# A change to a kernel

A Trainium2 kernel in raw Bass. Each change is traced through the code before it is run; then its result is given, and at the end why.

## The inputs

From the reference program:

~~~python
D_MODEL = 2048
BATCH = 1
SEQ = 256
DEPTH = 1
DEC_BATCH = 8
DEC_SEQ = 4
PAST_LEN = 256
PAGE_SIZE = 128
GDN_HEADS = 8
GDN_DK = 128
GDN_DV = 128
GDN_CONV = 4
GDN_CHUNK = 64
GDN_QK_W = GDN_HEADS * GDN_DK
GDN_V_W = GDN_HEADS * GDN_DV
DSA_HEADS = 8
DSA_KV_HEADS = 2
DSA_HEAD_DIM = 128
IDX_HEADS = 8
IDX_DIM = 64
IDX_SCALE = IDX_HEADS ** -0.5 * IDX_DIM ** -0.5
DSA_TOPK = 256
Q_BLOCK = 128
ROPE_THETA = 500000.0
ROPE_FRACTION = 4
D_FF = 5632
FFN_CONV = 3
NORM_EPS = 1e-6
kernel_name = "hybrid_gdn_dsa_convffn_decode_step"
~~~

The reference program's inputs, by name, type and shape:

~~~text
x_prompt: float32 [1, 256, 2048]
x_sample: float32 [8, 4, 2048]
c_prompt: float32 [1, 2048]
c_sample: float32 [8, 2048]
cache_k: float32 [1, 20, 128, 2, 128]
cache_v: float32 [1, 20, 128, 2, 128]
cache_idx_k: float32 [1, 20, 128, 64]
page_table: int32 [8, 2]
state_gdn: float32 [1, 8, 8, 128, 128]
state_gdn_conv: float32 [1, 8, 3, 3072]
state_ffn_conv: float32 [1, 8, 2, 11264]
w_ada: float32 [1, 2048, 12288]
b_ada: float32 [1, 12288]
g_norm1: float32 [1, 2048]
w_in: float32 [1, 2048, 10328]
w_gdn_conv: float32 [1, 4, 3072]
a_log: float32 [1, 8]
dt_bias: float32 [1, 8]
g_gdn_norm: float32 [1, 128]
w_gdn_out: float32 [1, 1024, 2048]
w_dsa_out: float32 [1, 1024, 2048]
w_o: float32 [1, 2048, 2048]
g_norm2: float32 [1, 2048]
w_up: float32 [1, 2048, 11264]
w_ffn_conv: float32 [1, 3, 11264]
b_ffn_conv: float32 [1, 11264]
w_down: float32 [1, 5632, 2048]
g_final: float32 [2048]
~~~

## The kernel

This version passes the check below. Parts that the changes do not touch are left out, as marked.

~~~python
from contextlib import ExitStack
import numpy as np
import concourse.bass as bass
from concourse import mybir
P = 128
D_MODEL, SEQ, DB, TS = 2048, 256, 8, 4
PAGE, PAST, NPOOL = 128, 256, 20
H, DK, CONV = 8, 128, 4
QH, KV, HD = 8, 2, 128
IH, ID = 8, 64
D_FF, FCONV = 5632, 3
ROPE_THETA, EPS = 500000.0, 1e-6
# ... lines 13 to 23 stand in the diff
NCH = FT // FC
LV = 7
L_S = PAST + TS
# ... lines 27 to 31 left out
V_BADA = 0
V_G1 = V_BADA + 6 * KT
V_G2 = V_G1 + KT
V_GF = V_G2 + KT
V_WC = V_GF + KT
V_WF = V_WC + CONV * QKV_T
# ... lines 38 to 55 stand in the diff
    c = {}
    c["ident"] = np.eye(P, dtype=f)
    c["ones"] = np.ones((P, P), f)
# ... lines 59 to 107 left out
def decoder_step(nc, A, O):
    f32, f32r, i32 = mybir.dt.float32, mybir.dt.float32r, mybir.dt.int32
    ALU, ACT, AX = mybir.AluOpType, mybir.ActivationFunctionType, mybir.AxisListType
    ds = bass.ds
    ctx = ExitStack()
    with ctx:
        base0 = ((nc.sbuf_base + 31) // 32) * 32
        class Place:
            def __init__(self, at):
                self.at = at
            def take(self, name, shape, dt=f32):
                size = 4 * int(np.prod(shape[1:]))
                t = nc.alloc_sbuf_tensor_at(name, shape, dt, offset=self.at)
                self.at += (size + 31) // 32 * 32
                return t
        fixed = Place(base0)
# ... lines 124 to 126 left out
        for name, size in CONST_SIZE.items():
            cv[name] = consts[:, off:off + size]
            off += size
        ident, ones = cv["ident"], cv["ones"]
# ... lines 131 to 135 left out
        causal = cv["causal"].rearrange("p (c k) -> p c k", c=2)
# ... lines 137 to 152 stand in the diff
        og_p = Place(rest_at)
# ... lines 154 to 156 left out
        qkv = pl.take("qkv", [P, QKV_T, N])
        z = pl.take("z", [P, Z_T, N])
        dsa_at = pl.at
# ... lines 160 to 165 stand in the diff
        cst = ip.take("cst", [P, QKV_T, HI_S + NS])
        cpt = ip.take("cpt", [P, QKV_T, CONV - 1])
# ... lines 168 to 173 left out
        np_ = Place(qkv_at)
        sq = np_.take("sq", [P, 2, N])
# ... lines 176 to 181 stand in the diff
        sqb = gp.take("sqb", [P, 2, N])
        nrm = gp.take("nrm", [P, 2, N])
        qk = gp.take("qk", [P, 2, N])
        rows_m = gp.take("rows_m", [H, 3, N])
        br = gp.take("br", [P, 3, N])
        e_p = gp.take("e_p", [P, 2, P])
# ... lines 188 to 202 stand in the diff
        r_s = gq.take("r_s", [NS, P])
        u_p = gq.take("u_p", [P, P])
# ... lines 205 to 215 left out
        dp = Place(ring_at)
        v_c = dp.take("v_c", [P, DB, PAST // PAGE, KV * HD])
        dq_ = Place(qkv_at)
        do_hi = dq_.take("do_hi", [P, QH, N], f32r)
# ... lines 220 to 227 stand in the diff
        wk_s = dr.take("wk_s", [NS, L_S])
        iw_t = dr.take("iw_t", [P, 2, IH])
# ... lines 230 to 232 left out
        assert dr.at <= rest_at, (dr.at, rest_at)
        dt_ = Place(tail_at)
# ... lines 235 to 242 stand in the diff
        q_m = dt2.take("q_m", [P, DB, NS])
# ... lines 244 to 273 left out
        bank = [ctx.enter_context(nc.psum_tensor(f"bank{i}", [P, 512], f32)) for i in range(8)]
        def sem(name):
# ... lines 276 to 282 stand in the diff
        const_in, x_in, x_back, out_done = sem("const_in"), sem("x_in"), sem("x_back"), sem("out_done")
        c_ready = sem("c_ready")
        sq_ready, sq_used, ssq_ready, rs_ready = sem("sq_ready"), sem("sq_used"), sem("ssq_ready"), sem("rs_ready")
        h_t, h_hi_ready, h_lo_ready = sem("h_t"), sem("h_hi_ready"), sem("h_lo_ready")
        conv_y, conv_used = sem("conv_y"), sem("conv_used")
        small_done = sem("small_done")
        row_dve, row_act, row_tr, row_end = sem("row_dve"), sem("row_act"), sem("row_tr"), sem("row_end")
        G = {n: sem("gdn_" + n) for n in (
            "sq ssq rowm bc nrm br qk gram kt e d t1 t1t x xs dt t kss ra rt rs u us kend qkd sa S1 ks rb sb o osq "
            "oss on sin spout ssout dve act").split()}
        X = {n: sem("dsa_" + n) for n in (
            "load rot rotd vt vtd iqm idx rel acc newk topk q rotq s m p pn pt ptm pts o on ot end outd ikn").split()}
        g_sig, mix_done = sem("g_sig"), sem("mix_done")
        x_done = sem("x_done")
        sil_done, act_ready, down_done = sem("sil_done"), sem("act_ready"), sem("down_done")
        y_ready = sem("y_ready")
        used = [0] * 4
        gbase = {}
        for name, groups, sets in (("ada1", 2 * KT // CT, 2), ("qkv", QKV_T // CT, 2), ("z", Z_T // CT, 2),
# ... lines 302 to 304 left out
            gbase[name] = list(used)
            for s_ in range(sets):
# ... lines 307 to 331 stand in the diff
            sp.wait_ge(G["spout"], 16 * H)
            sp.wait_ge(G["ssout"], 16 * H)
        @block.gpsimd
        def _(pool):
            for r in range(RAW):
                pool.sem_inc(raw_free[r], 1)
            pool.sem_inc(ring_free, RING)
# ... lines 339 to 351 stand in the diff
                        pool.wait_ge(h_hi_ready, i * 2 + base + s_ + 1)
                        k = i * 2 + s_
                        nc.gpsimd.tensor_tensor(h_lo[:, ds(k, 1), :].rearrange("p k n -> p (k n)"), hf[:, s_, :],
                                                h_hi[:, ds(k, 1), :].rearrange("p k n -> p (k n)").bitcast(f32),
                                                ALU.subtract).then_inc(h_lo_ready, 1)
            def run(name, first, count, per):
# ... lines 358 to 370 stand in the diff
            act.sem_inc(conv_used, 2)
# ... lines 372 to 378 stand in the diff
            act.dma_start(ptab[:, :], A["ptab"]).then_inc(X["load"], 16)
            def hi(name, j, i=0, per=0):
# ... lines 381 to 393 stand in the diff
                act.wait_ge(ssq_ready, n + 1)
                A_(rsb[:, :], bank[7][:, 0:N], ACT.Ln, bias=eps_c, scale=1.0 / D_MODEL)
                act.drain()
                A_(rsb[:, :], rsb[:, :], ACT.Exp, scale=-0.5).then_inc(rs_ready, 1)
            def h_round(base):
                with act.Fori(0, KT // 2) as i:
                    for s_ in range(2):
                        act.wait_ge(h_t, i * 2 + base + s_ + 1)
                        A_(h_hi[:, ds(i * 2 + s_, 1), :].rearrange("p k n -> p (k n)"), hf[:, s_, :],
                           ACT.Copy).then_inc(h_hi_ready, 1)
# ... lines 404 to 407 left out
            act.dma_start(cst[:, :, 0:HI_S], A["gdn_hist"].rearrange("p (t n) -> p t n", t=QKV_T)).then_inc(const_in, 16)
            LA = 2
# ... lines 410 to 462 left out
            act.dma_start(O["gdn_tail_s"].rearrange("p (t n) -> p t n", t=QKV_T), cst[:, :, HI_S + NS - HI_S:]).then_inc(out_done, 16)
            act.dma_start(O["gdn_tail_p"], cpt[:, :, :].rearrange("p t n -> p (t n)")).then_inc(out_done, 16)
            def g_load(h):
                act.dma_start(st_in[:, :, :].rearrange("p b n -> p (b n)"),
                              A["state"][ds(h, 1), :, :].rearrange("h p n -> (h p) n")).then_inc(G["sin"], 16)
            g_load(0)
            act.wait_ge(out_done, 32)
# ... lines 470 to 475 stand in the diff
                act.drain()
                A_(nrm[:, :, :], nrm[:, :, :], ACT.Exp, scale=-0.5).then_inc(G["nrm"], 1)
                act.wait_ge(G["bc"], h + 1)
                for m in range(3):
                    last = A_(br[:, m, :], bank[4 + m][:, 0:N], ACT.Copy)
                last.then_inc(G["br"], 1)
# ... lines 482 to 484 left out
                for l in range(1, LV):
                    act.wait_ge(G["x"], h * (LV - 1) + l)
# ... lines 487 to 492 stand in the diff
                        A_(r_s[:, :], bank[6][0:NS, P:2 * P], ACT.Copy)
                    A_(r_p[:, :], bank[6][:, 0:P], ACT.Copy).then_inc(G["rs"], 1)
                    act.wait_ge(G["u"], h * 2 + c + 1)
# ... lines 496 to 501 stand in the diff
                              st_out[:, :, :].rearrange("p b n -> p (b n)")).then_inc(G["ssout"], 16)
# ... lines 503 to 511 left out
            with ExitStack() as rs_:
                act.wait_ge(X["load"], 16)
                for b in range(DB):
                    for g in range(PAST // PAGE):
                        pid = act.value_load(ptab[0:1, 2 * b + g:2 * b + g + 1], min_val=0, max_val=NPOOL - 1)
                        act.dma_start(kt_c[:, b, :, PAGE * g:PAGE * (g + 1)],
                                      A["ck"][ds(pid, 1), :, :].rearrange("s p (k n) -> (s p) k n", k=KV)).then_inc(X["load"], 16)
# ... lines 519 to 523 left out
            act.dma_start(O["k"], dsa[:, QH:QH + KV, :].rearrange("p k n -> p (k n)")).then_inc(out_done, 16)
            act.dma_start(O["v"], dsa[:, QH + KV:QH + 2 * KV, :].rearrange("p k n -> p (k n)")).then_inc(out_done, 16)
# ... lines 526 to 531 left out
            A_(iw_s[:, :], bank[6][0:NS, 2 * IH:3 * IH], ACT.Copy, scale=IDX_SCALE).then_inc(X["vtd"], 1)
            for n in range(3 * IH):
# ... lines 534 to 538 left out
                else:
                    A_(rel[0:NS, n % 2, :], bank[2 + n % 2][0:NS, 0:L_S], ACT.Relu).then_inc(X["rel"], 1)
# ... lines 541 to 553 stand in the diff
                act.wait_ge(mix_done, i * 2 + g0 + 1)
                for c in range(CT):
                    last = A_(sg[:, which, c, :], bank[2 * bs + c][:, 0:N], ACT.Sigmoid)
                last.then_inc(g_sig, 1)
# ... lines 558 to 560 left out
            act.wait_ge(X["end"], QH)
# ... lines 562 to 575 left out
            bs, cnt = grp("out", 4, 4 * (KT // CT) - 1)
# ... lines 577 to 587 left out
            def ffn_silu(c0, q0, i):
                for c in range(CT):
                    t = i * FC + c0 + c
                    act.wait_ge(conv_y, QKV_T + i * FC + c0 + c + 1)
                    A_(fsil[:, c, :], fy[:, c, :], ACT.Silu,
                       bias=vec[:, ds(t + V_BF, 1)]).then_inc(sil_done, 1)
# ... lines 594 to 603 left out
            with act.Fori(0, NCH - 1) as i:
# ... lines 605 to 607 left out
                for j in range(4, 20):
                    hi("ffn", 16 + LA + j, i, 24)
# ... lines 610 to 616 stand in the diff
            act.dma_start(O["ffn_tail_p"], fpt[:, :, :].rearrange("p t n -> p (t n)")).then_inc(out_done, 16)
            norm_stats(2)
        @block.vector
        def _(dve):
            V = nc.vector
            T_, S_, STT, CP = V.tensor_tensor, V.tensor_scalar, V.scalar_tensor_tensor, V.tensor_copy
# ... lines 623 to 635 stand in the diff
# ... lines 636 to 736 left out
            def ada2(n, it):
                bs, cnt = grp("ada2", 1, n, it, 2)
                dve.wait_ge(grp_ready[bs], cnt + 1)
                cond(0, 2 * KT + (it * 2 + n) * CT).then_inc(grp_free[bs], 1)
            with dve.Fori(0, H) as h:
# ... lines 742 to 799 left out
# ... lines 800 to 806 stand in the diff
                    tv = tt[:, 0:w_, :].rearrange("p c n -> p (c n)")
                    T_(tv, tv, bank[5][:, 0:w_ * P], ALU.subtract)
# ... lines 809 to 825 left out
# ... lines 826 to 838 stand in the diff
                T_(o_b[:, :], o_b[:, :], row(z[:, ds(h, 1), :]), ALU.mult)
# ... lines 840 to 868 left out
            for n in range(3 * IH):
                dve.wait_ge(X["rel"], n + 1)
                h_ = n % IH
                if n < 2 * IH:
                    out_, in_, w_ = sc_p[:, n // IH, :], rel[:, n % 2, 0:SEQ], iw_t[:, n // IH, h_:h_ + 1]
# ... lines 874 to 913 left out
            with dve.Fori(0, QH) as h:
# ... lines 915 to 932 left out
                S_(stat[:, 0, 0:2], stat[:, 2, 0:2], -(HD ** -0.5), None, ALU.mult)
# ... lines 934 to 940 stand in the diff
# ... lines 941 to 951 left out
                for c in range(2):
                    S_(o_n[:, c, :], bank[7][:, c * P:(c + 1) * P], stat[:, 3, c:c + 1], None, ALU.mult)
# ... lines 954 to 965 stand in the diff
                for g0 in range(2):
                    for which in range(2):
                        bs, cnt = grp("out", 4, 4 * g0 + 2 + which, i, 8)
                        dve.wait_ge(g_sig, (i * 2 + g0) * 2 + which + 1)
                        dve.wait_ge(grp_ready[bs], cnt + 1)
# ... lines 971 to 993 left out
            with dve.Fori(0, 2) as i:
                for g in range(4):
                    bs, cnt = grp("wo", 4, g, i, 4)
# ... lines 997 to 1034 left out
            def ffn_down(g, idx, per):
                for m in range(KT // CT):
                    bs, cnt = grp("ffn", 4, g + m, idx, per)
# ... lines 1038 to 1055 left out
            with dve.Fori(0, KT // 2) as i:
                for s_ in range(2):
                    k = i * 2 + s_
                    xt = row(x[:, ds(k, 1), :])
                    last = STT(xt, xt, vec[:, ds(k + V_GF, 1)], rsb[:, :], ALU.mult, ALU.mult)
# ... lines 1061 to 1063 left out
        def _(pe):
            MM = nc.tensor.matmul
# ... lines 1066 to 1127 stand in the diff
                for g in range(2):
                    group("qkv", 2, g, 4 * g, 4, hh, hl, i, 2, 8)
# ... lines 1130 to 1137 left out
            for m, bk in ((0, 2), (3, 3)):
                for c in range(3):
                    w_ = P if c < 2 else NS
                    ins = tr(bank[bk][0:w_, c * H:(c + 1) * H], rows[:, m, c * P:c * P + w_], H)
            ins.then_inc(row_tr, 1)
            with pe.Fori(0, H) as h:
                def fill(n):
                    cond("ada2", n // 4, 4 * (n // 4), 1, h, 2, 8, only=n % 4)
                pe.wait_ge(G["rowm"], h + 1)
                pe.wait_ge(G["sq"], h + 1)
                MM(bank[2][:, 0:N], ones, sqb[:, 0, :], start=True, stop=True)
                MM(bank[3][:, 0:N], ones, sqb[:, 1, :], start=True, stop=True).then_inc(G["ssq"], 1)
# ... lines 1150 to 1156 stand in the diff
                       qk[:, :, c * P:(c + 1) * P], start=True, stop=True)
# ... lines 1158 to 1164 left out
                for b in range(DB):
                    v2 = lambda a: a.rearrange("p m (t b) -> p m t b", b=DB)[:, :, :, b]
# ... lines 1167 to 1173 stand in the diff
                tr(bank[3][0:NS, 2 * P:2 * P + NS], tt_s[:, 0, :], NS).then_inc(G["t1t"], 1)
                pe.wait_ge(G["ra"], h + 1)
                for l in range(1, LV):
                    pe.wait_ge(G["t"], h * LV + l)
                    for c in range(2):
                        if l == 1 and c == 1:
# ... lines 1180 to 1186 stand in the diff
                            MM(bank[6][0:NS, 0:NS], x_s[:, :], tt_s[:, 0, :], start=True, stop=True)
                        ins = MM(bank[5][:, c * P:(c + 1) * P], x_p[:, c, :], tt[:, c, :], start=True, stop=True)
                    if l < LV - 1:
                        for c in range(2):
                            ins = MM(bank[5][:, (2 + c) * P:(3 + c) * P], tt[:, c, :], x_p[:, c, :], start=True, stop=True)
                    ins.then_inc(G["dt"], 1)
                pe.wait_ge(G["t"], h * LV + LV)
# ... lines 1194 to 1202 left out
                MM(bank[2][:, SEQ:N], u_s[:, :], qkd_s[:, :], start=True, stop=True)
# ... lines 1204 to 1209 stand in the diff
                tr(bank[6][:, 0:P], r_t[:, :], P).then_inc(G["rt"], 1)
# ... lines 1211 to 1213 left out
# ... lines 1214 to 1219 stand in the diff
            turned = [(dsa[:, QH + m, :], 0) for m in range(KV)] + [(dsa[:, 12 + m, :], 1) for m in range(4)] + [(ikk[:, :], 1)]
            for n, (t_, kind) in enumerate(turned):
# ... lines 1222 to 1229 left out
            for c in range(3):
                w_ = P if c < 2 else NS
                ins = tr(bank[6][0:w_, c * IH:(c + 1) * IH], sm_iw[:, c * P:c * P + w_], IH)
            ins.then_inc(X["vt"], 1)
            pe.wait_ge(X["rotd"], len(turned))
            for n in range(3 * IH):
# ... lines 1236 to 1239 left out
                if n < 2 * IH:
                    c = n // IH
                    ins = MM(bank[2 + n % 2][:, 0:SEQ], dsa[pr, 12 + h_ // 2, c * P:(c + 1) * P], ikk[pr, 0:SEQ], start=True, stop=True)
                else:
                    if n == 2 * IH:
                        pe.wait_ge(X["newk"], 1)
                    for b in range(DB):
                        ins = MM(bank[2 + n % 2][0:NS, 0:L_S], iqm[pr, h_ // 2, b, :], ik_c[pr, b, :], start=(b == 0), stop=(b == DB - 1))
                ins.then_inc(X["idx"], 1)
            pe.wait_ge(X["rel"], 3 * IH)
            with pe.Fori(0, QH) as h:
                def fill(n):
# ... lines 1252 to 1259 stand in the diff
                MM(bank[3][:, P:P + SEQ], q_r[:, P:2 * P], kt_h[:, 0:SEQ], start=True, stop=True)
# ... lines 1261 to 1269 stand in the diff
                tr(bank[5][:, P:2 * P], s_p[:, P:2 * P], P)
                tr(bank[5][:, 2 * P:3 * P], s_p[:, 2 * P:3 * P], P)
# ... lines 1272 to 1278 stand in the diff
                MM(bank[7][:, 0:P], p_t[:, 0, :], vt(0), start=True, stop=True)
                MM(bank[7][:, P:2 * P], p_t[:, 1, :], vt(0), start=True, stop=False)
                MM(bank[7][:, P:2 * P], p_t[:, 2, :], vt(1), start=False, stop=True)
                for g in range(2):
# ... lines 1283 to 1294 stand in the diff
            with pe.Fori(0, 4) as i:
# ... lines 1296 to 1331 left out
def feature_major(a):
    t, f = a.shape
    return np.ascontiguousarray(a.reshape(t, f // P, P).transpose(2, 1, 0))
def columns(v):
    return v.reshape(-1, P).T
def kernel(**inputs):
    import concourse.bacc as bacc
    from concourse.bass_utils import run_bass_kernel_spmd
    I = {k: np.asarray(v) for k, v in inputs.items()}
# ... lines 1341 to 1344 left out
    small = np.concatenate([ik_w, ik_w, pad(a_w, 32), pad(b_w, 32), pad(iw_w, 64)], 1)
    parts = {}
# ... lines 1347 to 1358 left out
    for i in range(NCH):
        g0, v0 = up[2 * i], up[FT // 2 + 2 * i]
        g1, v1 = up[2 * i + 1], up[FT // 2 + 2 * i + 1]
# ... lines 1362 to 1375 stand in the diff
                               columns(I["g_gdn_norm"][0])], 1),
        "heads_v": np.stack([I["a_log"][0], I["dt_bias"][0]], 1),
# ... lines 1378 to 1413 left out
    c_ = np.ascontiguousarray
# ... lines 1415 to 1420 left out
~~~

## The check

Each version is built for the chip and then run in the instruction-level simulator with its race detector on. The run must end, and the outputs must be finite and agree with the reference within bounds. A version can fail by a data race, a semaphore race, a deadlock, NaN or inf, wrong values, a read of memory that it has not written, or a refusal by the build. The simulator fills memory that was never written with NaN and refuses most reads of bytes that still belong to an earlier tile.

## Change 1, to the kernel above

~~~diff
--- before.py
+++ after.py
@@ -13,11 +13,12 @@
 NS = DB * TS
 N = SEQ + NS
 NC = 1 + DB
+NCP = NC + NC % 2
 KT = D_MODEL // P
-NQC = 2 * SEQ // P - 2
 KS, CT = 4, 2
 SLOT = KS * CT * P
-RAW, RING = 4, 4
+RAW, RAW_A = 8, 4
+RING, RING_A = 4, 2
 QKV_T, Z_T, DSA_T = 3 * H, H, 16
 FT = D_FF // P
 FC = 4
@@ -38,18 +39,15 @@
 V_BF = V_WF + FCONV * 2 * FT
 V_GN = V_BF + 2 * FT
 V_ALL = V_GN + 1
-PHASES = [("ada1", 2 * KT // CT * (KT // KS), False), ("qkv", QKV_T // CT * (KT // KS), True),
-          ("z", Z_T // CT * (KT // KS), True), ("dsa", DSA_T // CT * (KT // KS), True),
-          ("small", KT // KS, True), ("ada2", 4 * KT // CT * (KT // KS), False),
-          ("out", (KT // CT) * (2 * (KT // KS) + 2 * (H // KS)), True),
-          ("wo", KT // CT * (KT // KS), True),
-          ("ffn", NCH * (2 * FC // CT * (KT // KS) + KT // CT), True)]
-BASE, SPLIT = {}, {}
-_b = _s = 0
-for _n, _c, _sp in PHASES:
-    BASE[_n], SPLIT[_n] = _b, _s
+PHASES = [("ada1", 2 * KT // CT * (KT // KS)), ("qkv", QKV_T // CT * (KT // KS)), ("z", Z_T // CT * (KT // KS)),
+          ("dsa", DSA_T // CT * (KT // KS)), ("small", KT // KS), ("ada2", 4 * KT // CT * (KT // KS)),
+          ("out", (KT // CT) * (2 * (KT // KS) + 2 * (H // KS))), ("wo", KT // CT * (KT // KS)),
+          ("ffn", NCH * (2 * FC // CT * (KT // KS) + KT // CT))]
+BASE = {}
+_b = 0
+for _n, _c in PHASES:
+    BASE[_n] = _b
     _b += _c
-    _s += _c * _sp
 NSLOTS = _b
 def constants():
     f = np.float32
@@ -137,16 +135,22 @@
         causal_s, sel, eps_c, one_c = cv["causal_s"], cv["sel"], cv["eps"], cv["one"]
         vec = fixed.take("vec", [P, V_ALL])
         ada = fixed.take("ada", [P, 6 * KT, NC])
-        cact = fixed.take("cact", [P, KT, NC])
+        cact = fixed.take("cact", [P, KT, 2, NCP], f32r)
         ptab = fixed.take("ptab", [1, DB * (PAST // PAGE)], i32)
         heads_v = fixed.take("heads_v", [H, 2])
         rsb = fixed.take("rsb", [P, N])
         h_hi = fixed.take("h_hi", [P, KT, N], f32r)
         h_lo = fixed.take("h_lo", [P, KT, N], f32r)
-        raw = fixed.take("raw", [P, RAW, KS, CT * P])
+        rest_a = Place(fixed.at).take("rest_a", [P, RAW_A, KS, CT * P], f32r)
+        raw_a = fixed.take("raw_a", [P, RAW_A, KS, CT * P])
+        hi_a = fixed.take("hi_a", [P, RING_A, KS, CT * P], f32r)
         ring_at = fixed.at
-        w_hi = fixed.take("w_hi", [P, RING, KS, CT * P], f32r)
-        w_lo = fixed.take("w_lo", [P, RING, KS, CT * P], f32r)
+        hi_b = fixed.take("hi_b", [P, RING - RING_A, KS, CT * P], f32r)
+        rest_b = Place(fixed.at).take("rest_b", [P, RAW - RAW_A, KS, CT * P], f32r)
+        raw_b = fixed.take("raw_b", [P, RAW - RAW_A, KS, CT * P])
+        raw = [raw_a[:, r, :, :] for r in range(RAW_A)] + [raw_b[:, r, :, :] for r in range(RAW - RAW_A)]
+        rest = [rest_a[:, r, :, :] for r in range(RAW_A)] + [rest_b[:, r, :, :] for r in range(RAW - RAW_A)]
+        w_hi = [hi_a[:, q, :, :] for q in range(RING_A)] + [hi_b[:, q, :, :] for q in range(RING - RING_A)]
         rest_at = fixed.at
         pl = Place(rest_at)
         x = pl.take("x", [P, KT, N])
@@ -160,6 +164,7 @@
         dsa = pl.take("dsa", [P, DSA_T, N])
         ikk = pl.take("ikk", [P, N])
         sm_iw = pl.take("sm_iw", [H, N])
+        rows_at = pl.at
         rows = pl.take("rows", [H, 4, N])
         tail_at = pl.at
         ip = Place(rest_at)
@@ -176,6 +181,7 @@
         ht = np_.take("ht", [P, 2, N])
         hf = np_.take("hf", [P, 2, N])
         amul = np_.take("amul", [P, KT, NC])
+        c_f = np_.take("c_f", [P, KT, NCP])
         gp = Place(ring_at)
         gc_t = gp.take("gc_t", [P, 3, H])
         ke_t = gp.take("ke_t", [P, 3, H])
@@ -188,15 +194,15 @@
         e_s = gp.take("e_s", [NS, NS])
         qkd_p = gp.take("qkd_p", [P, 2, P])
         qkd_s = gp.take("qkd_s", [NS, NS])
-        at_p = gp.take("at_p", [P, 2, P])
         at_s = gp.take("at_s", [NS, NS])
-        bt_p = gp.take("bt_p", [P, LV - 1, 2, P])
         bt_s = gp.take("bt_s", [NS, NS])
         tt = gp.take("tt", [P, 4, P])
         tt_s = gp.take("tt_s", [NS, 2, NS])
         x_p = gp.take("x_p", [P, 2, P])
         x_s = gp.take("x_s", [NS, NS])
         gq = Place(tail_at)
+        at_p = gq.take("at_p", [P, 2, P])
+        bt_p = gq.take("bt_p", [P, LV - 1, 2, P])
         r_t = gq.take("r_t", [P, P])
         r_ts = gq.take("r_ts", [P, NS])
         r_p = gq.take("r_p", [P, P])
@@ -220,8 +226,7 @@
         do_lo = dq_.take("do_lo", [P, QH, N], f32r)
         kt_c = dq_.take("kt_c", [P, DB, KV, L_S])
         assert dq_.at <= dsa_at
-        dr = Place(ring_at + 4 * DB * (PAST // PAGE) * KV * HD)
-        ik_c = dr.take("ik_c", [P, DB, L_S])
+        dr = Place(dp.at)
         sc_p = dr.take("sc_p", [P, 2, SEQ])
         wk_p = dr.take("wk_p", [P, 2, SEQ])
         sc_s = dr.take("sc_s", [NS, L_S])
@@ -235,8 +240,11 @@
         iqm = dt_.take("iqm", [P, 4, DB, NS])
         rel = dt_.take("rel", [P, 2, L_S])
         vtok = dt_.take("vtok", [P, 2, KV * HD])
-        bias_p = dt_.take("bias_p", [P, P + SEQ])
+        ik_c = dt_.take("ik_c", [P, DB, L_S])
         bias_s = dt_.take("bias_s", [NS, L_S])
+        dw = Place(rows_at)
+        bias_p = dw.take("bias_p", [P, P + SEQ])
+        assert dw.at <= tail_at
         du = Place(dsa_at + 12 * N * 4)
         dt2 = Place(tail_at)
         rtmp = dt2.take("rtmp", [P, N])
@@ -276,7 +284,8 @@
             return ctx.enter_context(nc.semaphore(name))
         raw_in = [sem(f"raw_in{i}") for i in range(RAW)]
         raw_free = [sem(f"raw_free{i}") for i in range(RAW)]
-        hi_ready, lo_ready = sem("hi_ready"), sem("lo_ready")
+        hi_ready = sem("hi_ready")
+        lo_ready, lo_dve = sem("lo_ready"), sem("lo_dve")
         ring_free = sem("ring_free")
         grp_ready = [sem(f"grp_ready{i}") for i in range(4)]
         grp_free = [sem(f"grp_free{i}") for i in range(4)]
@@ -307,25 +316,40 @@
                 used[s_] += groups // sets
         def grp(name, sets, g, i=0, per=0):
             return g % sets, gbase[name][g % sets] + g // sets + i * (per // sets)
+        stretches, uses = [], [0] * RAW
+        for first, end, size in ((0, BASE["ada2"], RAW), (BASE["ada2"], BASE["out"], RAW_A), (BASE["out"], NSLOTS, RAW)):
+            stretches.append((first, end, size, list(uses)))
+            for s_ in range(end - first):
+                uses[s_ % size] += 1
         def raw_at(name, j, i=0, per=0):
             s_ = BASE[name] + j
-            return s_ % RAW, s_ // RAW + i * (per // RAW)
+            first, _, size, before = next(t for t in stretches if t[0] <= s_ < t[1])
+            return (s_ - first) % size, before[(s_ - first) % size] + (s_ - first) // size + i * (per // size)
         def split_at(name, j, i=0, per=0):
-            s_ = SPLIT[name] + j
-            return s_ % RING, s_ + i * per
+            s_ = BASE[name] + j
+            return s_ % (RING_A if BASE["ada2"] <= s_ < BASE["out"] else RING), s_ + i * per
+        LO_DVE = BASE["qkv"] // 2
         block = ctx.enter_context(nc.Block())
         @block.sync
         def _(sp):
-            per = RAW
-            whole = NSLOTS // per
-            assert NSLOTS % per == 0
             def load(r, use, slot):
                 sp.wait_ge(raw_free[r], use + 1)
-                sp.dma_start(raw[:, r, :, :].rearrange("p k c -> p (k c)"),
+                sp.dma_start(raw[r].rearrange("p k c -> p (k c)"),
                              A["stream"][ds(slot, 1), :, :].rearrange("s p n -> (s p) n")).then_inc(raw_in[r], 16)
-            with sp.Fori(0, whole) as i:
-                for r in range(per):
-                    load(r, i, i * per + r)
+            for n, (first, end, size, before) in enumerate(stretches):
+                peel = 0
+                if n == 2:
+                    for r in range(size):
+                        if r == RAW_A:
+                            sp.wait_ge(X["end"], QH)
+                        load(r, before[r], first + r)
+                    peel = 1
+                loops = (end - first) // size
+                with sp.Fori(peel, loops) as i:
+                    for r in range(size):
+                        load(r, i + before[r], i * size + (first + r))
+                for r in range(end - first - loops * size):
+                    load(r, before[r] + loops, first + loops * size + r)
             sp.wait_ge(y_ready, KT // 2)
             sp.dma_start(O["y"], x[:, :, :].rearrange("p k n -> p (k n)")).then_inc(out_done, 16)
             sp.wait_ge(out_done, 16 * 8)
@@ -339,13 +363,10 @@
             pool.sem_inc(sq_used, 2)
             pool.sem_inc(h_lo_ready, 2)
             def lo(name, j, i=0, per=0):
-                r, use = raw_at(name, j, i, per)
+                r, _ = raw_at(name, j, i, per)
                 q, cnt = split_at(name, j, i, per)
                 pool.wait_ge(hi_ready, cnt + 1)
-                nc.gpsimd.tensor_tensor(w_lo[:, q, :, :], raw[:, r, :, :], w_hi[:, q, :, :].bitcast(f32),
-                                        ALU.subtract).then_inc(lo_ready, 1)
-                pool.wait_ge(lo_ready, cnt + 1)
-                pool.sem_inc(raw_free[r], 1)
+                nc.gpsimd.tensor_tensor(rest[r], raw[r], w_hi[q].bitcast(f32), ALU.subtract).then_inc(lo_ready, 1)
             def h_rest(base):
                 with pool.Fori(0, KT // 2) as i:
                     for s_ in range(2):
@@ -358,13 +379,19 @@
                 with pool.Fori(0, count // per) as i:
                     for j in range(per):
                         lo(name, first + j, i, per)
+            pool.wait_ge(c_ready, 1)
+            nc.gpsimd.tensor_tensor(cact[:, :, 1, :], c_f[:, :, :], cact[:, :, 0, :].bitcast(f32), ALU.subtract).then_inc(c_ready, 1)
+            with pool.Fori(0, LO_DVE // 4) as i:
+                for j in range(0, 8, 2):
+                    lo("ada1", j, i, 8)
             h_rest(0)
             run("qkv", 0, 48 + 16 + 32, 8)
             for j in range(KT // KS):
                 lo("small", j)
+            run("ada2", 0, 128, 8)
             run("out", 0, 96 + 32, 8)
             h_rest(KT)
-            run("ffn", 0, PHASES[-1][1], 8)
+            run("ffn", 0, NSLOTS - BASE["ffn"], 8)
         @block.scalar
         def _(act):
             A_ = nc.scalar.activation
@@ -372,7 +399,7 @@
             for g_ in range(4):
                 act.sem_inc(grp_free[g_], 1)
             act.dma_start(x[:, :, :].rearrange("p k n -> p (k n)"), A["x"]).then_inc(x_in, 16)
-            act.dma_start(cact[:, :, :].rearrange("p k n -> p (k n)"), A["c"]).then_inc(x_in, 16)
+            act.dma_start(c_f[:, :, :].rearrange("p k n -> p (k n)"), A["c"]).then_inc(x_in, 16)
             act.dma_start(consts[:, :], A["consts"]).then_inc(const_in, 16)
             act.dma_start(vec[:, :], A["vec"]).then_inc(const_in, 16)
             act.dma_start(heads_v[:, :], A["heads_v"]).then_inc(const_in, 16)
@@ -381,13 +408,18 @@
                 r, use = raw_at(name, j, i, per)
                 q, cnt = split_at(name, j, i, per)
                 act.wait_ge(raw_in[r], use * 16 + 16)
-                act.wait_ge(ring_free, cnt + 1)
-                A_(w_hi[:, q, :, :], raw[:, r, :, :], ACT.Copy).then_inc(hi_ready, 1)
+                act.wait_ge(ring_free, cnt + 1 + (RING - RING_A if name == "ada2" else 0))
+                A_(w_hi[q], raw[r], ACT.Copy).then_inc(hi_ready, 1)
             act.wait_ge(x_in, 32)
-            A_(cact[:, :, :], cact[:, :, :], ACT.Silu).then_inc(c_ready, 1)
+            A_(c_f[:, :, :], c_f[:, :, :], ACT.Silu)
+            act.drain()
+            A_(cact[:, :, 0, :], c_f[:, :, :], ACT.Copy).then_inc(c_ready, 1)
             def norm_stats(n):
                 with act.Fori(0, KT // 2) as i:
                     for s_ in range(2):
+                        if n == 0:
+                            for j in range(4):
+                                hi("ada1", 4 * s_ + j, i, 8)
                         act.wait_ge(sq_used, i * 2 + n * KT + s_ + 1)
                         A_(sq[:, s_, :], x[:, ds(i * 2 + s_, 1), :].rearrange("p k n -> p (k n)"),
                            ACT.Square).then_inc(sq_ready, 1)
@@ -470,6 +502,7 @@
             with act.Fori(0, H) as h:
                 A_(sqb[:, 0, :], qkv[:, ds(h, 1), :].rearrange("p k n -> p (k n)"), ACT.Square)
                 A_(sqb[:, 1, :], qkv[:, ds(h + H, 1), :].rearrange("p k n -> p (k n)"), ACT.Square).then_inc(G["sq"], 1)
+                hi("ada2", 0, h, 8)
                 act.wait_ge(G["ssq"], h + 1)
                 A_(nrm[:, 0, :], bank[2][:, 0:N], ACT.Ln, bias=eps_c)
                 A_(nrm[:, 1, :], bank[3][:, 0:N], ACT.Ln, bias=eps_c)
@@ -487,6 +520,7 @@
                     if l == 1:
                         A_(x_s[:, :], bank[4][0:NS, 2 * P:2 * P + NS], ACT.Copy)
                     A_(x_p[:, :, :].rearrange("p c n -> p (c n)"), bank[4][:, 0:2 * P], ACT.Copy).then_inc(G["xs"], 1)
+                    hi("ada2", l, h, 8)
                 for c in range(2):
                     act.wait_ge(G["rt"], h * 2 + c + 1)
                     if c == 0:
@@ -496,6 +530,7 @@
                     if c == 0:
                         A_(u_s[:, :], bank[6][0:NS, P:2 * P], ACT.Copy)
                     A_(u_p[:, :], bank[6][:, 0:P], ACT.Copy).then_inc(G["us"], 1)
+                hi("ada2", 7, h, 8)
                 act.wait_ge(G["o"], h + 1)
                 act.dma_start(O["state_p"][ds(h, 1), :, :].rearrange("h p n -> (h p) n"), st_p[:, :]).then_inc(G["spout"], 16)
                 act.dma_start(O["state_s"][ds(h, 1), :, :].rearrange("h p n -> (h p) n"),
@@ -541,13 +576,19 @@
             act.wait_ge(X["load"], 16 * (1 + 3 * DB * (PAST // PAGE)))
             sc_ = HD ** -0.5
             with act.Fori(0, QH) as h:
+                hi("ada2", 8 * H, h, 8)
+                hi("ada2", 8 * H + 1, h, 8)
                 act.wait_ge(X["m"], h + 1)
                 A_(s_p[:, 0:P], s_p[:, 0:P], ACT.Exp, bias=stat[:, 0, 0:1], scale=sc_, accum_out=stat[:, 1, 0:1])
                 A_(s_p[:, P:], s_p[:, P:], ACT.Exp, bias=stat[:, 0, 1:2], scale=sc_, accum_out=stat[:, 1, 1:2])
                 A_(s_s[:, :], s_s[:, :], ACT.Exp, bias=stat[0:NS, 0, 2:3], scale=sc_,
                    accum_out=stat[0:NS, 1, 2:3]).then_inc(X["p"], 1)
+                hi("ada2", 8 * H + 2, h, 8)
+                hi("ada2", 8 * H + 3, h, 8)
                 act.wait_ge(X["pt"], h + 1)
                 A_(p_t[:, :, :].rearrange("p c n -> p (c n)"), bank[5][:, 0:3 * P], ACT.Copy).then_inc(X["pts"], 1)
+                for j in range(4, 8):
+                    hi("ada2", 8 * H + j, h, 8)
             def gate_tiles(which, i, g0):
                 bs, cnt = grp("out", 4, 4 * g0 + which, i, 8)
                 act.wait_ge(grp_ready[bs], cnt + 1)
@@ -610,7 +651,7 @@
                 ffn_silu(2, 0, i + 1)
                 for j in range(20, 24):
                     hi("ffn", 16 + LA + j, i, 24)
-            for j in range(16 + LA + 24 * (NCH - 1), PHASES[-1][1]):
+            for j in range(16 + LA + 24 * (NCH - 1), NSLOTS - BASE["ffn"]):
                 hi("ffn", j)
             act.wait_ge(down_done, NCH * KT)
             act.dma_start(O["ffn_tail_s"].rearrange("p (t n) -> p t n", t=2 * FT), fst[:, :, NS:]).then_inc(out_done, 16)
@@ -623,13 +664,22 @@
             row = lambda a: a.rearrange("p k n -> p (k n)")
             def cond(base, tiles):
                 for c in range(CT):
-                    last = S_(row(ada[:, ds(tiles + c, 1), :]), bank[base + c][:, 0:NC], vec[:, ds(tiles + c + V_BADA, 1)], None, ALU.add)
+                    S_(row(ada[:, ds(tiles + c, 1), :]), bank[base + c][:, NCP:NCP + NC], vec[:, ds(tiles + c + V_BADA, 1)], None, ALU.add)
+                dve.drain()
+                for c in range(CT):
+                    a_ = row(ada[:, ds(tiles + c, 1), :])
+                    last = T_(a_, bank[base + c][:, 0:NC], a_, ALU.add)
                 return last
             dve.sem_inc(mix_done, 1)
             dve.wait_ge(x_in, 32)
             dve.wait_ge(const_in, 48)
             with dve.Fori(0, KT // CT) as i:
                 for g in range(2):
+                    for j in (4 * g + 1, 4 * g + 3):
+                        r, _ = raw_at("ada1", j, i, 8)
+                        q, n = split_at("ada1", j, i, 8)
+                        dve.wait_ge(hi_ready, n + 1)
+                        T_(rest[r], raw[r], w_hi[q].bitcast(f32), ALU.subtract).then_inc(lo_dve, 1)
                     bs, cnt = grp("ada1", 2, g, i, 2)
                     dve.wait_ge(grp_ready[bs], cnt + 1)
                     cond(2 * bs, (i * 2 + g) * CT).then_inc(grp_free[bs], 1)
@@ -800,7 +850,7 @@
                 dve.drain()
                 dve.sem_inc(G["t"], 1)
                 for l in range(1, LV):
-                    if l == 3:
+                    if l == 5:
                         ada2(0, h)
                     dve.wait_ge(G["dt"], h * (LV - 1) + l)
                     w_ = 4 if l < LV - 1 else 2
@@ -826,13 +876,13 @@
                 for m, bk in enumerate((5, 7)):
                     so = st_out[:, 4 * m:4 * m + 4, :].rearrange("p b n -> p (b n)")
                     T_(so, so, bank[bk][:, :], ALU.add)
-                ada2(1, h)
                 dve.wait_ge(G["sb"], h + 1)
                 STT(st_p[:, :], st_p[:, :], br[:, 2, SEQ - 1:SEQ], bank[3][:, 0:P], ALU.mult, ALU.add)
                 CP(o_b[:, 0:SEQ], bank[2][:, 0:SEQ])
                 T_(o_b[:, SEQ:], bank[2][:, SEQ:N], o_add[:, :], ALU.add)
                 dve.drain()
                 dve.sem_inc(G["o"], 1)
+                ada2(1, h)
                 dve.wait_ge(G["on"], h + 1)
                 STT(o_b[:, :], o_b[:, :], vec[:, V_GN:V_GN + 1], nrm[:, 0, :], ALU.mult, ALU.mult)
                 dve.drain()
@@ -934,7 +984,6 @@
                 S_(stat[0:NS, 0, 2:3], stat[0:NS, 2, 2:3], -(HD ** -0.5), None, ALU.mult)
                 dve.drain()
                 dve.sem_inc(X["m"], 1)
-                ada2(0, h + H)
                 dve.wait_ge(X["p"], h + 1)
                 T_(pn[:, :].rearrange("p (t b) -> p t b", b=DB), s_s[:, PAST:].unsqueeze(2).to_broadcast([NS, TS, DB]),
                    smask[0:NS, 3, :].rearrange("p (t b) -> p t b", b=DB), ALU.mult)
@@ -954,12 +1003,13 @@
                 S_(o_ns[:, :], bank[2][0:NS, 0:P], stat[0:NS, 3, 2:3], None, ALU.mult)
                 dve.drain()
                 dve.sem_inc(X["on"], 1)
-                ada2(1, h + H)
+                ada2(0, h + H)
                 dve.wait_ge(X["ot"], h + 1)
                 CP(row(do_hi[:, ds(h, 1), :]), bank[3][:, 0:N])
                 dve.drain()
                 T_(row(do_lo[:, ds(h, 1), :]), bank[3][:, 0:N], row(do_hi[:, ds(h, 1), :]).bitcast(f32), ALU.subtract)
                 dve.drain()
+                ada2(1, h + H)
                 dve.sem_inc(X["end"], 1)
             dve.wait_ge(out_done, 16 * 5)
             with dve.Fori(0, 4) as i:
@@ -1066,62 +1116,86 @@
             row = lambda a: a.rearrange("p k n -> p (k n)")
             def tr(out, in_, n):
                 return nc.tensor.transpose(out, in_, ident[0:n, 0:n])
+            def wait_rest(name, j, i, per):
+                _, cnt = split_at(name, j, i, per)
+                if name != "ada1":
+                    pe.wait_ge(lo_ready, cnt + (1 - LO_DVE))
+                elif j % 2 == 0:
+                    pe.wait_ge(lo_ready, i * (per // 2) + (j // 2 + 1))
+                else:
+                    pe.wait_ge(lo_dve, i * (per // 2) + (j // 2 + 1))
             def cond(name, g, j0, sets, i=0, per_g=0, per_j=0, only=None):
                 bs, cnt = grp(name, sets, g, i, per_g)
                 if only is None or only == 0:
                     pe.wait_ge(grp_free[bs], cnt + 1)
                 for s_ in range(KT // KS) if only is None else (only,):
-                    r, use = raw_at(name, j0 + s_, i, per_j)
-                    pe.wait_ge(raw_in[r], use * 16 + 16)
+                    j = j0 + s_
+                    r, use = raw_at(name, j, i, per_j)
+                    q, n = split_at(name, j, i, per_j)
+                    pe.wait_ge(hi_ready, n + 1)
                     for k in range(KS):
                         for c in range(CT):
-                            kk = s_ * KS + k
-                            last = MM(bank[2 * bs + c][:, 0:NC], raw[:, r, k, c * P:(c + 1) * P], cact[:, kk, :],
-                                      start=(kk == 0), stop=(kk == KT - 1))
+                            last = MM(bank[2 * bs + c][:, 0:2 * NCP], w_hi[q][:, k, c * P:(c + 1) * P],
+                                      cact[:, s_ * KS + k, :, :].rearrange("p m n -> p (m n)"),
+                                      start=(s_ == 0 and k == 0), stop=False)
+                    wait_rest(name, j, i, per_j)
+                    for k in range(KS):
+                        for c in range(CT):
+                            last = MM(bank[2 * bs + c][:, 0:NCP], rest[r][:, k, c * P:(c + 1) * P],
+                                      cact[:, s_ * KS + k, 0, :], start=False, stop=(s_ * KS + k == KT - 1))
+                            if k == 0 and c == 0:
+                                last.then_inc(ring_free, 1)
                     last.then_inc(raw_free[r], 1)
                     if s_ == KT // KS - 1:
                         pe.wait_ge(raw_free[r], use + 2)
                         pe.sem_inc(grp_ready[bs], 1)
-            def slot(name, j, hi_of, lo_of, banks, first, last_, i=0, per=0, done=None):
+            def slot(name, j, hi_of, lo_of, banks, first, last_, i=0, per=0):
+                r, _ = raw_at(name, j, i, per)
                 q, cnt = split_at(name, j, i, per)
                 pe.wait_ge(hi_ready, cnt + 1)
                 for k in range(KS):
                     for c in range(CT):
-                        w_ = w_hi[:, q, k, c * P:(c + 1) * P]
+                        w_ = w_hi[q][:, k, c * P:(c + 1) * P]
                         MM(banks[c][:, 0:N], w_, hi_of(k), start=(first and k == 0), stop=False)
-                        MM(banks[c][:, 0:N], w_, lo_of(k), start=False, stop=False)
-                pe.wait_ge(lo_ready, cnt + 1)
+                        ins = MM(banks[c][:, 0:N], w_, lo_of(k), start=False, stop=False)
+                wait_rest(name, j, i, per)
                 for k in range(KS):
                     for c in range(CT):
-                        ins = MM(banks[c][:, 0:N], w_lo[:, q, k, c * P:(c + 1) * P], hi_of(k),
+                        ins = MM(banks[c][:, 0:N], rest[r][:, k, c * P:(c + 1) * P], hi_of(k),
                                  start=False, stop=(last_ and k == KS - 1))
-                if done is not None:
-                    ins.then_inc(done, 1)
-                return ins
+                        if k == 0 and c == 0:
+                            ins.then_inc(ring_free, 1)
+                ins.then_inc(raw_free[r], 1)
             def group(name, sets, g, j0, nslots, hi_t, lo_t, i=0, per_g=0, per_j=0, k0=0):
                 bs, cnt = grp(name, sets, g, i, per_g)
                 banks = (bank[2 * bs], bank[2 * bs + 1])
                 pe.wait_ge(grp_free[bs], cnt + 1)
                 for s_ in range(nslots):
-                    ins = slot(name, j0 + s_, lambda k: hi_t(s_ * KS + k), lambda k: lo_t(s_ * KS + k), banks,
-                               s_ == 0, s_ == nslots - 1, i, per_j, ring_free)
-                q, c_ = split_at(name, j0 + nslots - 1, i, per_j)
-                pe.wait_ge(ring_free, c_ + 1 + RING)
+                    slot(name, j0 + s_, lambda k: hi_t(s_ * KS + k), lambda k: lo_t(s_ * KS + k), banks,
+                         s_ == 0, s_ == nslots - 1, i, per_j)
+                r, use = raw_at(name, j0 + nslots - 1, i, per_j)
+                pe.wait_ge(raw_free[r], use + 2)
                 pe.sem_inc(grp_ready[bs], 1)
             hh, hl = (lambda k: h_hi[:, k, :]), (lambda k: h_lo[:, k, :])
+            def norm_part(n, s_, i=0):
+                pe.wait_ge(sq_ready, 2 * i + (n * KT + s_ + 1))
+                MM(bank[7][:, 0:N], ones, sq[:, s_ % 2, :], start=(s_ == 0), stop=(s_ == KT - 1)).then_inc(sq_used, 1)
             def norm_sum_all(n):
-                for s_ in range(KT):
-                    pe.wait_ge(sq_ready, n * KT + s_ + 1)
-                    ins = MM(bank[7][:, 0:N], ones, sq[:, s_ % 2, :], start=(s_ == 0), stop=(s_ == KT - 1))
-                    ins.then_inc(sq_used, 1)
+                for s_ in range(KT if n else 0):
+                    norm_part(n, s_)
                 pe.wait_ge(sq_used, (n + 1) * KT + 2)
                 pe.sem_inc(ssq_ready, 1)
             pe.wait_ge(const_in, 48)
+            pe.wait_ge(c_ready, 2)
+            def ada1_pair(first, i=0):
+                for g in range(2):
+                    cond("ada1", first + g, 4 * (first + g), 2, i, 2, 8)
+                    norm_part(0, first + g, i)
+            ada1_pair(0)
+            with pe.Fori(0, KT // CT - 2) as i:
+                ada1_pair(2, i)
+            ada1_pair(KT - 2)
             norm_sum_all(0)
-            pe.wait_ge(c_ready, 1)
-            with pe.Fori(0, KT // CT) as i:
-                for g in range(2):
-                    cond("ada1", g, 4 * g, 2, i, 2, 8)
             pe.wait_ge(h_lo_ready, KT + 2)
             pe.wait_ge(h_hi_ready, KT)
             with pe.Fori(0, 6) as i:
@@ -1150,7 +1224,6 @@
                 for m in range(3):
                     ins = MM(bank[4 + m][:, 0:N], ones[0:H, :], rows_m[:, m, :], start=True, stop=True)
                 ins.then_inc(G["bc"], 1)
-                fill(0)
                 pe.wait_ge(G["qk"], h + 1)
                 for c in range(2):
                     MM(bank[2][:, c * 2 * P:(c + 1) * 2 * P].rearrange("p (m n) -> p m n", m=2), qk[:, 1, c * P:(c + 1) * P],
@@ -1167,7 +1240,6 @@
                     ins = MM(v2(bank[6][:, 0:2 * NS].rearrange("p (m n) -> p m n", m=2)), st_in[:, b, :], v2(qk[:, :, SEQ:]),
                              start=True, stop=True)
                 ins.then_inc(G["kss"], 1)
-                fill(1)
                 pe.wait_ge(G["t1"], h + 1)
                 for c in range(2):
                     tr(bank[3][:, c * P:(c + 1) * P], tt[:, c, :], P)
@@ -1180,7 +1252,7 @@
                             MM(bank[4][0:NS, 2 * P:2 * P + NS], bt_s[:, :], tt_s[:, 1, :], start=True, stop=True)
                         ins = MM(bank[4][:, c * P:(c + 1) * P], bt_p[:, l - 1, c, :], tt[:, 2 + c, :], start=True, stop=True)
                     ins.then_inc(G["x"], 1)
-                    fill(l + 1)
+                    fill(l - 1)
                     pe.wait_ge(G["xs"], h * (LV - 1) + l)
                     for c in range(2):
                         if l == 1 and c == 1:
@@ -1204,6 +1276,7 @@
                 for b in range(DB):
                     ins = MM(bank[5 if b < 4 else 7][:, (b % 4) * P:(b % 4 + 1) * P], kmask[:, b, :], u_s[:, :], start=True, stop=True)
                 ins.then_inc(G["sa"], 1)
+                fill(6)
                 pe.wait_ge(G["S1"], h + 1)
                 MM(bank[4][:, 0:P], st_p[:, :], qk[:, 1, P:2 * P], start=True, stop=True).then_inc(G["ks"], 1)
                 pe.wait_ge(G["rb"], h + 1)
@@ -1214,6 +1287,7 @@
                 MM(bank[2][:, P:2 * P], st_p[:, :], qdec[:, :], start=True, stop=False)
                 MM(bank[2][:, P:2 * P], u_p[:, :], qkd_p[:, 1, :], start=False, stop=True)
                 MM(bank[3][:, 0:P], kend[:, 1, :], u_p[:, :], start=True, stop=True).then_inc(G["sb"], 1)
+                fill(7)
                 pe.wait_ge(G["osq"], h + 1)
                 MM(bank[7][:, 0:N], ones, sqb[:, 0, :], start=True, stop=True).then_inc(G["oss"], 1)
                 pe.wait_ge(G["dve"], h + 1)
@@ -1252,8 +1326,6 @@
                     cond("ada2", 2 * H + n // 4, 8 * H + 4 * (n // 4), 1, h, 2, 8, only=n % 4)
                 kv = (h >> 2).with_bounds(min_val=0, max_val=KV - 1)
                 MM(bank[2][:, 0:N], rotm[:, 0, :], row(dsa[:, ds(h, 1), :]), start=True, stop=True).then_inc(X["rotq"], 1)
-                fill(0)
-                fill(1)
                 pe.wait_ge(X["q"], h + 1)
                 kt_h = row(dsa[:, ds(kv + QH, 1), :])
                 MM(bank[3][:, 0:P], q_r[:, 0:P], kt_h[:, 0:P], start=True, stop=True)
@@ -1261,9 +1333,8 @@
                 for b in range(DB):
                     ins = MM(bank[4][0:NS, 0:L_S], q_m[:, b, :], row(kt_c[:, b, ds(kv, 1), :]), start=(b == 0), stop=(b == DB - 1))
                 ins.then_inc(X["s"], 1)
-                fill(2)
-                fill(3)
-                fill(4)
+                fill(0)
+                fill(1)
                 pe.wait_ge(X["p"], h + 1)
                 pe.wait_ge(X["pn"], h + 1)
                 tr(bank[5][:, 0:P], s_p[:, 0:P], P)
@@ -1272,7 +1343,7 @@
                 for g in range(2):
                     tr(bank[6][:, g * NS:(g + 1) * NS], s_s[:, g * PAGE:(g + 1) * PAGE], NS)
                 tr(bank[6][0:NS, 2 * NS:3 * NS], pn[:, :], NS).then_inc(X["pt"], 1)
-                fill(5)
+                fill(2)
                 pe.wait_ge(X["pts"], h + 1)
                 pe.wait_ge(X["ptm"], h + 1)
                 vt = lambda c: vtok[:, c, ds(kv * HD, HD)]
@@ -1283,12 +1354,15 @@
                     for b in range(DB):
                         MM(bank[2][0:NS, 0:P], p_tm[:, g, b, :], v_c[:, b, g, ds(kv * HD, HD)], start=(g == 0 and b == 0), stop=False)
                 MM(bank[2][0:NS, 0:P], pn_t[:, :], vtok_s[:, ds(kv * HD, HD)], start=False, stop=True).then_inc(X["o"], 1)
-                fill(6)
-                fill(7)
+                fill(3)
+                fill(4)
                 pe.wait_ge(X["on"], h + 1)
                 for c in range(2):
                     tr(bank[3][:, c * P:(c + 1) * P], o_n[:, c, :], P)
                 tr(bank[3][:, SEQ:N], o_ns[:, :], NS).then_inc(X["ot"], 1)
+                fill(5)
+                fill(6)
+                fill(7)
                 pe.wait_ge(X["end"], h + 1)
             oh, ol = (lambda k: og_hi[:, k, :]), (lambda k: og_lo[:, k, :])
             dh, dl = (lambda k: do_hi[:, k, :]), (lambda k: do_lo[:, k, :])
@@ -1362,14 +1436,14 @@
         seq += [g0, v0] + ([dn[:, i - 1]] if i else []) + [g1, v1]
     seq.append(dn[:, NCH - 1])
     parts["ffn"] = np.concatenate(seq)
-    stream = np.concatenate([parts[n] for n, _, _ in PHASES])
+    stream = np.concatenate([parts[n] for n, _ in PHASES])
     assert stream.shape == (NSLOTS, P, SLOT)
     time_major = lambda a: a.transpose(1, 0, 2).reshape(-1, a.shape[-1])
     c = constants()
     A = {
         "stream": stream,
         "x": feature_major(np.concatenate([I["x_prompt"][0], time_major(I["x_sample"])])).reshape(P, -1),
-        "c": feature_major(np.concatenate([I["c_prompt"], I["c_sample"]])).reshape(P, -1),
+        "c": feature_major(np.concatenate([I["c_prompt"], I["c_sample"], np.zeros((NCP - NC, D_MODEL), np.float32)])).reshape(P, -1),
         "consts": np.concatenate([c[n].reshape(P, -1) for n in CONST_SIZE], 1),
         "vec": np.concatenate([columns(I["b_ada"][0]), columns(I["g_norm1"][0]), columns(I["g_norm2"][0]), columns(I["g_final"]),
                                columns(I["w_gdn_conv"][0]), columns(I["w_ffn_conv"][0]), columns(I["b_ffn_conv"][0]),
~~~

### Trace

1. Hunks in order.
   - Constants: `NCP`=10, `RAW`=8/`RAW_A`=4, `RING`=4/`RING_A`=2; `PHASES` loses its split flag.
   - SBUF: `cact` becomes [P,16,2,10] f32r. `rest_a/rest_b` lie on `raw_a/raw_b`, `hi_a` is kept apart, and `ring_at` now starts at `hi_b`. `c_f` is new. `at_p/bt_p` and `ik_c` move to the tail, `bias_p` to `rows_at`.
   - Semaphores: `lo_dve` is new. `raw_at`/`split_at` and the loader work by stretches.
   - Pool: `lo` in place, `c_f` remainder, even ada1 slots, and ada2.
   - ACT: Silu/Copy, and `hi("ada1")`/`hi("ada2")` interleaved.
   - DVE: two-part `cond`, odd ada1 slots, moved `ada2`.
   - PE: `wait_rest`, `cond`, `slot`, `group`, `norm_part`, `ada1_pair`, moved `fill`.
   - Host: padded `c`.

2. Slot numbers. The counts are ada1 64, qkv 48, z 16, dsa 32, small 4, ada2 128, out 8*(8+4)=96, wo 32, ffn 264. The bases are 0, 64, 112, 128, 160, 164, 292, 388, 420; `NSLOTS`=684. Stretch 0 is 164 slots: 20 rounds of 8 plus 4, leaving uses 21 on r0-3 and 20 on r4-7. Stretch 1 is 128 = 32 rounds of 4, giving 53 on r0-3. Stretch 2 is 392 = 49 rounds exactly. The loader's remainder loads 160..163 with use 20, and its peel loads 292..299 before `Fori(1, 49)`. `raw_at("ada2",0,h,8)` gives use 21+2h, matching the loader's slot 164+8h.

3. Does in-place `rest` destroy bytes still needed? ACT reads `raw[r]` for `hi`, and Pool or DVE waits `hi_ready` cnt+1 before overwriting it. PE reads `rest[r]` after `wait_rest`, then `last.then_inc(raw_free[r], 1)`. The loader waits use+1, so the next DMA follows PE's last read. PE's own wait of use+2 counts Pool's initial 1 plus use+1 releases.

4. Early release of `w_hi`: `ring_free` rises on the first rest matmul. The Trainium skill's TensorE page states that matmuls start and complete in program order, so all earlier `w_hi` matmuls are done. `wait_rest` ahead of it covers the subtractor's read of `w_hi[q]`.

5. Ring switches. Slot 164 waits for 167 = 4 initial plus 163 releases, covering slots through 162; its q0 was last used by 160. Within ada2, slot s needs s-2 released, the right depth for two buffers. Back at 292, the wait of 293 covers only slots through 288, while q0 was last used by 290. Could ACT overwrite it early? DVE runs `ada2(1, h + H)` before `sem_inc(X["end"], 1)`, and that needs the last group ready. ACT's printed `act.wait_ge(X["end"], QH)` precedes the out groups; the first `hi("out")` itself is in left-out lines, so no fault is shown here.

6. ada1 remainders. Pool makes 8 trips with j=0,2,4,6, giving 32; DVE takes the odd ones, also 32. PE at pair `first`=2, i=0, j=8 waits `lo_ready` 5: slots 0,2,4,6,8. j=9 waits `lo_dve` 5. At j=63 it waits 32. For qkv slot 64 the wait is 64+1-32=33, the first Pool remainder after ada1.

7. Start-up cycle? ACT does hi 0-3, square 0, hi 4-7, square 1, hi 8-11, then needs `sq_used` 3, which `norm_part(0,0)` gives. Its hi slot 4 needs slot 0 released. PE's group 0 needs DVE slots 1 and 3, which DVE does before waiting for group 0. DVE then does 5 and 7 for group 1. The middle trip s_=2+2i+g waits `sq_ready` 2i+s_+1, and stop falls at s_=15. Bank 7 is apart from banks 0-3. No cycle.

8. `cact` values. ACT drains between Silu and Copy, then `c_ready`=1; Pool subtracts and makes it 2; PE waits 2. Columns 0:10 hold w_hi*c_hi + w_lo*c_hi, and 10:20 hold w_hi*c_lo. DVE adds bias to 10:19, drains, then adds 0:9. Each instruction has one PSUM input. The full 20 columns are written from the first `start=True`, so later 10-column adds meet set bits. Padding is zero from the host. Good values, and the dropped lo*lo term is tiny. `c_f` lies in the qkv area; the PE wait on 2 orders its last read before any qkv result.

9. GDN fills. ACT supplies hi 0, then hi l after `xs` l, then hi 7. PE's `fill(l-1)` follows `x` l. At l=1 hi 0 exists; at l=6, fill 5 uses hi 5, issued after `xs` 5. hi 2 needs fill 0, which PE did before waiting on `xs` 1. Fill 4 waits `grp_free` from `ada2(0,h)` at DVE l=5, which needs only fill 3. Fill 7 needs hi 7, which precedes ACT's wait on `o`. DVE reaches `ada2(1)` after `o`. At h=7 the same counts hold.

10. Attention fills. hi 0,1 come first; fills 0,1 release them, so hi 2,3 proceed after `p`. Fill 2 precedes the `pts` wait, so hi 4 can go. Fill 3 precedes DVE's `ada2(0)`, which follows `on`; fill 4 waits for that. hi 7 needs fill 5, after `ot`. `ada2(1)` needs fill 7, and `end` follows. No circle at h=0 or h=7.

11. Aliases at `ring_at`. The area is 8192+16384=24576 bytes. ada2 uses only `raw_a` and `hi_a`, so GDN scratch and `v_c` may hold it. Slots 156-159 were the last on `raw_b`, done before small. SP waits `X["end"]` 8 before loading r=4. `v_c` takes 16384; the printed `sc_p`, `wk_p`, `sc_s`, `wk_s`, `iw_t` add about 6272, and `assert dr.at <= rest_at` guards the rest.

12. Tail moves. `bias_p` is 1536 bytes in `rows`' 4608, and `rows` is a GDN row buffer, dead by attention. `ik_c` takes 8320 bytes in the tail, over GDN tail scratch. Could its DMA, issued from ACT, meet the last state DMA still reading `st_out`? The placing of `st_out` and the waits before the cache loads are left out. The printed lines show no missing wait, so this remains open risk. The tail total cannot be formed.

13. Changed signatures: `slot` loses `done`, and its printed caller `group` agrees. `raw`, `w_hi` as lists are indexed `[r]`, `[q]` at every printed use.

14. Weighing: every printed count, ring depth and cross-wait closes. The riskiest new access is `ik_c` in the tail, whose ordering lies in unseen lines; the riskiest printed one, `rest[r]` over `raw[r]`, is closed by `wait_ge(hi_ready, cnt + 1)` and `wait_rest`. The forecast is a pass, with a data race at `ik_c` the main alternative.

Verdict before the run: it passes the check (chance of passing: 71 in 100).

### Result

The version passed the check.

## Why change 1 passed

A near version failed with a data race:

~~~text
RaceCondition: Single-core race (core 0)
WRITE(hi_a_60) without proper synchronization with prior op READ(hi_a_60) which is Pool instruction #7, but this WRITE is only synchronized with Pool instructions through #6.
Prior Instruction I-414 :  PL TensorTensor wait:S[hi_ready]>=R[Pool_tmp_411] out=[dt.float32r@rest_a_58_set:[[4096, 128], [1, 1024]]] in=[dt.float32@raw_a_59_set:[[4096, 128], [1, 1024]], dt.float32@hi_a_60_set:[[2048, 128], [1, 1024]]] op=AluOpType.subtract  update:S[lo_ready]++1
[cut]
~~~

From that version to this one:

~~~diff
--- before.py
+++ after.py
@@ -1139,5 +1139,4 @@
                                       cact[:, s_ * KS + k, :, :].rearrange("p m n -> p (m n)"),
                                       start=(s_ == 0 and k == 0), stop=False)
-                    last.then_inc(ring_free, 1)
                     wait_rest(name, j, i, per_j)
                     for k in range(KS):
@@ -1145,4 +1144,6 @@
                             last = MM(bank[2 * bs + c][:, 0:NCP], rest[r][:, k, c * P:(c + 1) * P],
                                       cact[:, s_ * KS + k, 0, :], start=False, stop=(s_ * KS + k == KT - 1))
+                            if k == 0 and c == 0:
+                                last.then_inc(ring_free, 1)
                     last.then_inc(raw_free[r], 1)
                     if s_ == KT // KS - 1:
@@ -1158,5 +1159,4 @@
                         MM(banks[c][:, 0:N], w_, hi_of(k), start=(first and k == 0), stop=False)
                         ins = MM(banks[c][:, 0:N], w_, lo_of(k), start=False, stop=False)
-                ins.then_inc(ring_free, 1)
                 wait_rest(name, j, i, per)
                 for k in range(KS):
@@ -1164,4 +1164,6 @@
                         ins = MM(banks[c][:, 0:N], rest[r][:, k, c * P:(c + 1) * P], hi_of(k),
                                  start=False, stop=(last_ and k == KS - 1))
+                        if k == 0 and c == 0:
+                            ins.then_inc(ring_free, 1)
                 ins.then_inc(raw_free[r], 1)
             def group(name, sets, g, j0, nslots, hi_t, lo_t, i=0, per_g=0, per_j=0, k0=0):
~~~

The riskiest point is the reuse of `w_hi[q]`. It has two readers besides PE's own passes: Pool's `tensor_tensor(rest[r], raw[r], w_hi[q].bitcast(f32), ALU.subtract)`, and for odd ada1 slots DVE's `T_` of the same form. ACT refills the slot after waiting on `raw_in[r]`, which shows that the new raw data has landed, and on `ring_free`, so that increment must also imply the subtraction is finished.

The near version put `ring_free` on the last `w_hi` matmul, before `wait_rest`. It proved only PE's reads. The message says so: a WRITE to `hi_a_60` was ordered with Pool only through #6, while its prior reader, the subtraction, is Pool #7. The writer is likely ACT's `A_(w_hi[q], raw[r], ACT.Copy)`; the message does not name it or the slot.

Here PE passes `wait_rest` (`lo_ready` or `lo_dve`) first, and the first `rest[r]` matmul carries `ring_free`. The Trainium skill's TensorE page has matmuls completing in program order, so that one increment covers the earlier `w_hi` matmuls and the subtraction. The deciding rule, that a release must cover every reader that the overwriting engine's other waits do not cover, comes from the code's semaphores and the message. An unordered overwrite would likely corrupt the remainder on a chip (not run).

The trace in hindsight. The forecast was right. Step 4 decided it: it named both the early `w_hi` reads and the subtractor's read, covered by `wait_rest`.

Step 7 is false in "s_=2+2i+g waits `sq_ready` 2i+s_+1". `norm_part` gets s_=2+g and adds 2i itself, so the wait is 2i+g+3; at i=1, g=0 it is 5, not 7. The conclusion of no cycle stands.

Steps 5 and 12 leaned on left-out lines for the first `hi("out")` and for `ik_c` against `st_out`. The pass settles both for the simulator's check only.

To carry over. When a buffer's release moves to another engine's instruction, list every reader of that buffer and check that the release covers each one: here the releasing matmul comes after a wait on Pool's or DVE's subtraction, and PE's own earlier `w_hi` matmuls complete before it in program order.
